# SBUF layout rework: the transposed cached key and the key output tile move into the k/v region, and an unused placeholder is dropped

A Trainium2 kernel in raw Bass, reviewed for correctness before it was run.

## The reference

~~~python
import math
import jax, jax.numpy as jnp
from jax import lax
import numpy as np
D_MODEL = 1024
BATCH = 1
SEQ = 128
DEPTH = 2
DEC_BATCH = 1
DEC_SEQ = 512
PAST_LEN = 128
GRID_W = 64
HEAD_DIM = 64
N_HEADS = 8
N_KV_HEADS = 2
GROUP = N_HEADS // N_KV_HEADS
ATTN_W = N_HEADS * HEAD_DIM
KV_W = N_KV_HEADS * HEAD_DIM
WINDOW = 128
BLOCK = 128
HY_W = 512
FILT_EMB = 33
FILT_BANDS = (FILT_EMB - 1) // 2
FILT_HIDDEN = 64
D_FF = 2816
CONV_W = 3
ROPE_BASE = 10000.0
LN_EPS = 1e-5
DEEPNORM_ALPHA = (2 * DEPTH) ** 0.25
DEEPNORM_BETA = (8 * DEPTH) ** -0.25
IN_COLS = ATTN_W + 2 * KV_W + 3 * HY_W + 2 * D_MODEL
SPLITS = [ATTN_W, ATTN_W + KV_W, ATTN_W + 2 * KV_W, ATTN_W + 2 * KV_W + 3 * HY_W,
          ATTN_W + 2 * KV_W + 3 * HY_W + D_MODEL]
kernel_name = 'hybrid_dit_swa_hyena_deepnorm_step'
def layer_norm(x, g, b):
    xf = x.astype(jnp.float32)
    mu = jnp.mean(xf, axis=-1, keepdims=True)
    var = jnp.mean(jnp.square(xf - mu), axis=-1, keepdims=True)
    y = (xf - mu) * lax.rsqrt(var + LN_EPS) * g.astype(jnp.float32) + b.astype(jnp.float32)
    return y.astype(x.dtype)
def centred_dwconv(x, w, b):
    L = x.shape[1]
    xp = jnp.pad(x, ((0, 0), (1, 1), (0, 0)))
    return xp[:, :L] * w[0] + xp[:, 1:L + 1] * w[1] + xp[:, 2:] * w[2] + b
def axial_rope(x):
    L = x.shape[1]
    rows = L // GRID_W
    r, col = jnp.meshgrid(jnp.arange(rows), jnp.arange(GRID_W), indexing='ij')
    pos = jnp.stack([r.reshape(-1), col.reshape(-1)], axis=-1).astype(jnp.float32)
    half = HEAD_DIM // 2
    inv_freq = 1.0 / (ROPE_BASE ** (jnp.arange(0, half, 2, dtype=jnp.float32) / half))
    ang = pos[:, :, None] * inv_freq
    ang = jnp.stack([ang, ang], axis=-2).reshape(L, HEAD_DIM)
    cos = jnp.cos(ang)[None, :, None, :]
    sin = jnp.sin(ang)[None, :, None, :]
    xf = x.astype(jnp.float32)
    xa = xf.reshape(x.shape[:-1] + (2, 2, HEAD_DIM // 4))
    rot = jnp.stack([-xa[..., 1, :], xa[..., 0, :]], axis=-2).reshape(x.shape)
    return (xf * cos + rot * sin).astype(x.dtype)
def softmax_with_sink(logits, sink):
    s = sink[None, :, :, None, None]
    m = jnp.maximum(jnp.max(logits, axis=-1, keepdims=True), s)
    e = jnp.exp(logits - m)
    return e / (jnp.sum(e, axis=-1, keepdims=True) + jnp.exp(s - m))
def context_attention(q, k, v, sink):
    B, Lc = q.shape[:2]
    nb = Lc // BLOCK
    qb = q.reshape(B, nb, BLOCK, N_KV_HEADS, GROUP, HEAD_DIM).transpose(1, 0, 2, 3, 4, 5)
    s_sink = sink.reshape(N_KV_HEADS, GROUP).astype(jnp.float32)
    kf = k.astype(jnp.float32)
    vf = v.astype(jnp.float32)
    scale = HEAD_DIM ** -0.5
    def one_block(qblk):
        logits = jnp.einsum('bqkgd,bskd->bkgqs', qblk.astype(jnp.float32), kf) * scale
        p = softmax_with_sink(logits, s_sink)
        return jnp.einsum('bkgqs,bskd->bqkgd', p, vf)
    out = lax.map(one_block, qb)
    return out.transpose(1, 0, 2, 3, 4, 5).reshape(B, Lc, ATTN_W).astype(q.dtype)
def latent_attention(q, k, v, k_ctx, v_ctx, sink):
    B, L = q.shape[:2]
    Lc = k_ctx.shape[1]
    nb = L // BLOCK
    span = BLOCK + 2 * WINDOW
    qb = q.reshape(B, nb, BLOCK, N_KV_HEADS, GROUP, HEAD_DIM).transpose(1, 0, 2, 3, 4, 5)
    kp = jnp.pad(k.astype(jnp.float32), ((0, 0), (WINDOW, WINDOW), (0, 0), (0, 0)))
    vp = jnp.pad(v.astype(jnp.float32), ((0, 0), (WINDOW, WINDOW), (0, 0), (0, 0)))
    kc = k_ctx.astype(jnp.float32)
    vc = v_ctx.astype(jnp.float32)
    s_sink = sink.reshape(N_KV_HEADS, GROUP).astype(jnp.float32)
    scale = HEAD_DIM ** -0.5
    def one_block(args):
        bi, qblk = args
        start = bi * BLOCK
        kb = lax.dynamic_slice_in_dim(kp, start, span, axis=1)
        vb = lax.dynamic_slice_in_dim(vp, start, span, axis=1)
        qpos = start + jnp.arange(BLOCK)
        kpos = start - WINDOW + jnp.arange(span)
        mask = (jnp.abs(qpos[:, None] - kpos[None, :]) <= WINDOW) & (kpos >= 0)[None, :] & (kpos < L)[None, :]
        qf = qblk.astype(jnp.float32)
        l_ctx = jnp.einsum('bqkgd,bskd->bkgqs', qf, kc) * scale
        l_band = jnp.einsum('bqkgd,bskd->bkgqs', qf, kb) * scale
        l_band = jnp.where(mask[None, None, None], l_band, -jnp.inf)
        p = softmax_with_sink(jnp.concatenate([l_ctx, l_band], axis=-1), s_sink)
        return (jnp.einsum('bkgqs,bskd->bqkgd', p[..., :Lc], vc)
                + jnp.einsum('bkgqs,bskd->bqkgd', p[..., Lc:], vb))
    out = lax.map(one_block, (jnp.arange(nb), qb))
    return out.transpose(1, 0, 2, 3, 4, 5).reshape(B, L, ATTN_W).astype(q.dtype)
def hyena_decay_rates():
    target = 1e-2
    max_decay = math.log(target) / 0.3
    min_decay = math.log(target) / 1.5
    return jnp.abs(jnp.linspace(min_decay, max_decay, HY_W, dtype=jnp.float32))
def hyena_filters(L, lp):
    t = jnp.linspace(0.0, 1.0, L, dtype=jnp.float32)[:, None]
    w = 2.0 * math.pi * jnp.arange(L, dtype=jnp.float32) / L
    f = jnp.linspace(1e-4, FILT_BANDS - 1, FILT_BANDS, dtype=jnp.float32)
    zr = w[:, None] * f[None, :]
    feats = jnp.concatenate([t, jnp.cos(zr), -jnp.sin(zr)], axis=-1)
    h = jnp.sin(lp['filt_freq1'].astype(jnp.float32) * (feats @ lp['filt_w1'].astype(jnp.float32) + lp['filt_b1'].astype(jnp.float32)))
    h = jnp.sin(lp['filt_freq2'].astype(jnp.float32) * (h @ lp['filt_w2'].astype(jnp.float32) + lp['filt_b2'].astype(jnp.float32)))
    h = (h @ lp['filt_w3'].astype(jnp.float32)).reshape(L, 2, HY_W)
    window = jnp.exp(-t * hyena_decay_rates()[None, :])
    return h * window[:, None, :]
def bidir_long_conv(u, h, bias):
    L, C = u.shape[1], u.shape[2]
    g = jnp.concatenate([h[:, 0], jnp.zeros((1, C), jnp.float32), h[:0:-1, 1]], axis=0)
    U = jnp.fft.rfft(u, n=2 * L, axis=1)
    G = jnp.fft.rfft(g, n=2 * L, axis=0)
    y = jnp.fft.irfft(U * G[None], n=2 * L, axis=1)[:, :L]
    return y + u * bias
def hyena_branch(z, lp):
    z = centred_dwconv(z, lp['hy_conv_w'], lp['hy_conv_b'])
    x0, x1, u = jnp.split(z, 3, axis=-1)
    h = hyena_filters(z.shape[1], lp)
    y = bidir_long_conv((x1 * u).astype(jnp.float32), h, lp['hy_bias'].astype(jnp.float32))
    return x0 * y.astype(z.dtype)
def conv_ffn(h, lp):
    gate, val = jnp.split(h @ lp['w_up'], 2, axis=-1)
    gate = centred_dwconv(gate, lp['ffn_conv_w'], lp['ffn_conv_b'])
    return (jax.nn.gelu(gate, approximate=False) * val) @ lp['w_down']
def trunk_layer(x, cond, lp, ctx_k=None, ctx_v=None):
    mod = jax.nn.silu(cond) @ lp['w_ada'] + lp['b_ada']
    sh1, sc1, g1, sh2, sc2, g2 = jnp.split(mod[:, None, :], 6, axis=-1)
    B, L, _ = x.shape
    h = x * (1.0 + sc1) + sh1
    q, k, v, z_hy, gate_a, gate_b = jnp.split(h @ lp['w_in'], SPLITS, axis=-1)
    q = q.reshape(B, L, N_HEADS, HEAD_DIM)
    k = k.reshape(B, L, N_KV_HEADS, HEAD_DIM)
    v = v.reshape(B, L, N_KV_HEADS, HEAD_DIM)
    if ctx_k is None:
        attn = context_attention(q, k, v, lp['attn_sink'])
    else:
        attn = latent_attention(axial_rope(q), axial_rope(k), v, ctx_k, ctx_v, lp['attn_sink'])
    hy = hyena_branch(z_hy, lp)
    merged = jax.nn.sigmoid(gate_a) * (attn @ lp['w_pa']) + jax.nn.sigmoid(gate_b) * (hy @ lp['w_pb'])
    x = layer_norm(DEEPNORM_ALPHA * x + g1 * (merged @ lp['w_out']), lp['ln1_g'], lp['ln1_b'])
    ffn = conv_ffn(x * (1.0 + sc2) + sh2, lp)
    x = layer_norm(DEEPNORM_ALPHA * x + g2 * ffn, lp['ln2_g'], lp['ln2_b'])
    return x, k, v
def setup_inputs(seed: int = 0) -> dict:
    key = jax.random.key(seed)
    ks = jax.random.split(key, 32)
    def nrm(k, shape, scale):
        return jax.random.normal(k, shape, jnp.float32) * scale
    return {
        'x_prompt': nrm(ks[0], (BATCH, SEQ, D_MODEL), 1.0),
        'x_sample': nrm(ks[1], (DEC_BATCH, DEC_SEQ, D_MODEL), 1.0),
        'cache_k': nrm(ks[2], (DEC_BATCH, DEPTH, PAST_LEN, N_KV_HEADS, HEAD_DIM), 1.0),
        'cache_v': nrm(ks[3], (DEC_BATCH, DEPTH, PAST_LEN, N_KV_HEADS, HEAD_DIM), 1.0),
        'c': nrm(ks[4], (DEC_BATCH, D_MODEL), 1.0),
        'c_ctx': nrm(ks[5], (D_MODEL,), 1.0),
        'w_ada': nrm(ks[6], (DEPTH, D_MODEL, 6 * D_MODEL), D_MODEL ** -0.5),
        'b_ada': nrm(ks[7], (DEPTH, 6 * D_MODEL), 0.01),
        'w_in': nrm(ks[8], (DEPTH, D_MODEL, IN_COLS), D_MODEL ** -0.5),
        'attn_sink': nrm(ks[9], (DEPTH, N_HEADS), 1.0),
        'hy_conv_w': nrm(ks[10], (DEPTH, CONV_W, 3 * HY_W), CONV_W ** -0.5),
        'hy_conv_b': nrm(ks[11], (DEPTH, 3 * HY_W), 0.01),
        'filt_w1': nrm(ks[12], (DEPTH, FILT_EMB, FILT_HIDDEN), FILT_EMB ** -0.5),
        'filt_b1': nrm(ks[13], (DEPTH, FILT_HIDDEN), 0.01),
        'filt_freq1': 1.0 + nrm(ks[14], (DEPTH, FILT_HIDDEN), 0.01),
        'filt_w2': nrm(ks[15], (DEPTH, FILT_HIDDEN, FILT_HIDDEN), FILT_HIDDEN ** -0.5),
        'filt_b2': nrm(ks[16], (DEPTH, FILT_HIDDEN), 0.01),
        'filt_freq2': 1.0 + nrm(ks[17], (DEPTH, FILT_HIDDEN), 0.01),
        'filt_w3': nrm(ks[18], (DEPTH, FILT_HIDDEN, 2 * HY_W), FILT_HIDDEN ** -0.5),
        'hy_bias': nrm(ks[19], (DEPTH, HY_W), 1.0),
        'w_pa': nrm(ks[20], (DEPTH, ATTN_W, D_MODEL), ATTN_W ** -0.5),
        'w_pb': nrm(ks[21], (DEPTH, HY_W, D_MODEL), HY_W ** -0.5),
        'w_out': nrm(ks[22], (DEPTH, D_MODEL, D_MODEL), D_MODEL ** -0.5 * DEEPNORM_BETA),
        'ln1_g': 1.0 + nrm(ks[23], (DEPTH, D_MODEL), 0.01),
        'ln1_b': nrm(ks[24], (DEPTH, D_MODEL), 0.01),
        'w_up': nrm(ks[25], (DEPTH, D_MODEL, 2 * D_FF), D_MODEL ** -0.5),
        'ffn_conv_w': nrm(ks[26], (DEPTH, CONV_W, D_FF), CONV_W ** -0.5),
        'ffn_conv_b': nrm(ks[27], (DEPTH, D_FF), 0.01),
        'w_down': nrm(ks[28], (DEPTH, D_FF, D_MODEL), D_FF ** -0.5 * DEEPNORM_BETA),
        'ln2_g': 1.0 + nrm(ks[29], (DEPTH, D_MODEL), 0.01),
        'ln2_b': nrm(ks[30], (DEPTH, D_MODEL), 0.01),
    }
def reference(x_prompt, x_sample, cache_k, cache_v, c, c_ctx, w_ada, b_ada, w_in, attn_sink,
              hy_conv_w, hy_conv_b, filt_w1, filt_b1, filt_freq1, filt_w2, filt_b2, filt_freq2,
              filt_w3, hy_bias, w_pa, w_pb, w_out, ln1_g, ln1_b, w_up, ffn_conv_w, ffn_conv_b,
              w_down, ln2_g, ln2_b):
    y_prompt = x_prompt
    y_sample = x_sample
    keys, values = [], []
    for l in range(DEPTH):
        lp = {
            'w_ada': w_ada[l], 'b_ada': b_ada[l], 'w_in': w_in[l], 'attn_sink': attn_sink[l],
            'hy_conv_w': hy_conv_w[l], 'hy_conv_b': hy_conv_b[l],
            'filt_w1': filt_w1[l], 'filt_b1': filt_b1[l], 'filt_freq1': filt_freq1[l],
            'filt_w2': filt_w2[l], 'filt_b2': filt_b2[l], 'filt_freq2': filt_freq2[l],
            'filt_w3': filt_w3[l], 'hy_bias': hy_bias[l],
            'w_pa': w_pa[l], 'w_pb': w_pb[l], 'w_out': w_out[l], 'ln1_g': ln1_g[l], 'ln1_b': ln1_b[l],
            'w_up': w_up[l], 'ffn_conv_w': ffn_conv_w[l], 'ffn_conv_b': ffn_conv_b[l],
            'w_down': w_down[l], 'ln2_g': ln2_g[l], 'ln2_b': ln2_b[l],
        }
        y_prompt, k_l, v_l = trunk_layer(y_prompt, c_ctx[None, :], lp)
        keys.append(k_l)
        values.append(v_l)
        y_sample, _, _ = trunk_layer(y_sample, c, lp, cache_k[:, l], cache_v[:, l])
    new_cache_k = jnp.stack(keys, axis=1)
    new_cache_v = jnp.stack(values, axis=1)
    return (y_prompt, y_sample, new_cache_k, new_cache_v)
_drawn_inputs = setup_inputs
def setup_inputs(seed=0):
    import zlib
    import numpy as np
    out = dict(_drawn_inputs(seed))
    spreads = {}
    factors = {'cache_k': 8.0,
     'cache_v': 7.622,
     'attn_sink': 8.0,
     'filt_freq1': 6.267,
     'filt_freq2': 3.875,
     'ln1_g': 3.356,
     'ln1_b': 2.882,
     'ffn_conv_b': 8.0,
     'ln2_g': 3.355,
     'ln2_b': 8.323}
    for name, (base, spread) in spreads.items():
        noise = np.random.default_rng([zlib.crc32(name.encode()), seed]).standard_normal(out[name].shape)
        drawn = base * np.exp(spread * noise) if base else spread * noise
        out[name] = __import__('jax').numpy.asarray(drawn.astype(out[name].dtype))
    for name, factor in factors.items():
        out[name] = (out[name] * factor).astype(out[name].dtype)
    return out
~~~

## The kernel before

This version passed the check below.

Parts that the change does not touch are left out, as marked.

~~~python
import math
from contextlib import ExitStack
import numpy as np
import concourse.bass as bass
from concourse import mybir
F32 = mybir.dt.float32
F32R = mybir.dt.float32r
BF16 = mybir.dt.bfloat16
ACT = mybir.ActivationFunctionType
ALU = mybir.AluOpType
P = 128
D_MODEL, DEPTH = 1024, 2
SEQ, DEC_SEQ, PAST = 128, 512, 128
HD, NH, NKV = 64, 8, 2
HY_W, D_FF = 512, 2816
ALPHA = (2 * DEPTH) ** 0.25
LN_EPS = 1e-5
KD = D_MODEL // P
NB = (SEQ + DEC_SEQ) // P
ROW = SEQ + DEC_SEQ + 4
HALF = ROW // 2
C0, L0 = 1, SEQ + 3
CTX, LAT = slice(C0, C0 + SEQ), slice(L0, L0 + DEC_SEQ)
NFF = D_FF // P
FH = NFF // 2
NHY = HY_W // P
CHUNK = 2048
ADA_STEPS = 6 * D_MODEL // 256
ADA_FIRST = 2 * D_MODEL // 256
ADA_GROUP = D_MODEL // 256
DOWN_W = FH * P
F0_BLOCKS, F1_BLOCKS = 14, 16
GEMM = ([("q", 0), ("q", 1), ("k", 0), ("v", 0)] + [("z", i) for i in range(6)]
        + [("F", 1), ("F", 0), ("I", 0), ("F", 1), ("I", 1)]
        + [x for m in range(KD) for x in (("gate", m), ("proj", m))]
        + [("out", i) for i in range(4)]
        + [("up", j) for j in range(FH)] + [("down", m) for m in range(KD)]
        + [("up", FH + j) for j in range(FH)] + [("down", KD + m) for m in range(KD)])
NG = len(GEMM)
WIDTH = {"q": 2048, "k": 1024, "v": 1024, "z": 2048, "gate": 2048, "proj": 1024, "out": 2048,
         "up": 2048, "down": DOWN_W}
WG = [g for g in range(NG) if GEMM[g][0] not in "FI"]
def width(g):
    kind, i = GEMM[g]
    if kind == "F":
        return (F0_BLOCKS, F1_BLOCKS)[i] * P
    return CHUNK if kind == "I" else WIDTH[kind]
def stream():
    order = [(0, "ada", s) for s in range(ADA_FIRST)]
    for layer in range(DEPTH):
        for g in range(NG):
            order.append((layer, "g", g))
            if layer == 0:
                order += [(to, "ada", s) for to, s in ADA_SLOTS.get(g - 1, [])]
    return order
def at_g(kind, i=0, nth=0):
    return [g for g in range(NG) if GEMM[g] == (kind, i)][nth]
ADA_LATER = [(0, s) for s in range(ADA_FIRST, ADA_STEPS)] + [(1, s) for s in range(ADA_STEPS)]
ADA_SLOTS = {}
_due = list(ADA_LATER)
for _m in range(KD):
    _n = 1 + _m % 2
    ADA_SLOTS[at_g("gate", _m)], _due = _due[:_n], _due[_n:]
for _g in ([at_g("up", _j) for _j in range(2, FH)] + [at_g("down", _m) for _m in range(KD)]
           + [at_g("up", _j) for _j in range(FH, 2 * FH)]):
    ADA_SLOTS[_g], _due = _due[:1], _due[1:]
assert not _due and DEPTH == 2
PAR = {}
NPAR = 0
for _name, _n in (("b_ada", 48), ("hy_w", 36), ("hy_b", 12), ("hy_bias", 4), ("ln1_g", 8),
                  ("ln1_b", 8), ("ln2_g", 8), ("ln2_b", 8), ("ff_w", 66), ("ff_b", 22),
                  ("sink", 8), ("cache_k", 128), ("cache_v", 128)):
    PAR[_name] = NPAR
    NPAR += _n
FEAT = 33
NT = 2 * (SEQ + DEC_SEQ)
PAIRS = 5
SH1, SC1, G1, SH2, SC2, G2 = (8 * _i for _i in range(6))
KEYS = [[("own", 0, 1)], [("lat", 0, 2), ("ctx", 0, 1)], [("ctx", 0, 1), ("lat", 0, 3)],
        [("ctx", 0, 1), ("lat", 1, 3)], [("ctx", 0, 1), ("lat", 2, 2)]]
MASK_AT = [0, 2, 0, 0, 0]
TWO_PI_PARTS = (6.28125, 0.0019350051879882812, 3.0199159819120541e-07)
MAGIC = 12582912.0
KV_SPACE = 3 * HY_W
EVENTS = dict(
    params_in=16, trig_in=16, w3_in=16, win_in=16 * 4, mod_done=6, w_hi=NG, w_split=NG,
    h_hi=5 * KD, h_ready=4 * KD, hg_ready=KD, x_scaled=2 * KD,
    qkv_mm=10, qkv_out=10, rot_mm=5, rot_out=5, vt_mm=2, vt_out=4,
    z_mm=12, z_raw=12, z_acc=12, z_out=12, xu_ready=4,
    qk_mm=40, qk_out=40, soft_m=5, exp_out=40,
    pt_mm=40, pt_act=20, pt_dve=20, pv_mm=40, osb_out=5, ot_mm=5, at_hi=5, at_lo=5,
    filt_mm=10, filt_out=10, gs_src=10, gs_hi=10, gs_ready=10, gsp_mm=10, gsp_out=10,
    ut_mm=5, ut_out=5, us_src=4, us_hi=9, us_ready=9, usp_mm=10, usp_out=10,
    y_src=10, y_hi=10, y_ready=10, cinv_mm=1, cinv_out=1, linv_mm=4, hy_src=4, hy_hi=4, hy_ready=4,
    gate_mm=16, gate_out=16, proj_mm=16, proj_out=16, m_src=8, m_hi=8, m_ready=8,
    out_mm=16, out_out=16, up_mm=48, up_raw=24, up_acc=24, up_taps=22, up_gelu=22, up_out=22,
    act_hi=22, act_ready=22, down_mm=32, down_out=32, sq_out=22, sum1_out=16, sum2_out=16,
    mean_mm=4, mean_sq=4, stat_mm=4, ln_var=4, ln_sqrt=4, ln_rstd=4, ln_mid=4 * KD, ln_norm=4 * KD,
    mod_ffn=1, pads_h=3, pads_at=1, kv_dma=32, dve_order=1, act_order=1, pool_order=1,
)
CREDIT = dict(w_split=2, down_mm=2, m_ready=1)
H_FFN, H_NEXT = 2 * KD, 4 * KD
def half(h):
    return slice(HALF * h, HALF * (h + 1))
def groups(h):
    return ((0, C0, C0 + SEQ), (1, L0, HALF)) if h == 0 else ((1, HALF, ROW - 1),)
def out_i(m, h):
    return 2 * m + 1 + h if m < 4 else m + 5 + 4 * h
def down_i(hf, m, h):
    return 16 * hf + (2 * m + 1 + h if hf == 0 or m < 6 else m + 7 + 2 * h)
def sq_i(w, m, h):
    if w == 0:
        return m + 1 + (4 * h if m >= 4 else 0)
    return 12 + m + 1 + (2 * h if m >= 6 else 0)
def sum_i(w, m, h):
    if w == 0:
        return m + (3 * h if m >= 4 else 0)
    return 9 + m + (h if m >= 6 else 0)
class Counts:
    def __init__(self, order):
        self.order = order
        self.layer, self.n = 0, {}
    def start(self, layer):
        self.layer = layer
    def raised(self, event):
        self.n[event] = self.n.get(event, 0) + 1
        return 1
    def slot_of(self, g):
        return (self.layer * NG + g) % 2
    def due(self, event, n):
        return self.layer * EVENTS[event] + CREDIT.get(event, 0) + n
    def prev(self, event, n):
        return (self.layer - 1) * EVENTS[event] + CREDIT.get(event, 0) + n
    def now(self, event):
        return CREDIT.get(event, 0) + self.n[event]
    def end(self):
        for e, n in self.n.items():
            assert e == self.order or n == DEPTH * EVENTS[e], (e, n, EVENTS[e])
def _program(nc, A):
    st = ExitStack()
    sem = {n: st.enter_context(nc.semaphore(n)) for n in EVENTS}
    for n in ("raw0", "raw1", "ada_mm", "row_first", "col_mm", "ada_t",
              "cond_rows_in", "cond_rows", "b_next_in", "cond_in", "x_in", "consts_in", "x_zero",
              "cond_ready", "mod_next", "aff_ffn", "aff_next", "x_norm", "x_tr", "x_row", "mlp_mm", "mlp_arg", "mlp_sin", "mlp_order", "mask_done",
              "y_mm", "y_out", "y_out_act", "y_dma"):
        sem[n] = st.enter_context(nc.semaphore(n))
    def sb(name, shape, dt=F32, where=st):
        return where.enter_context(nc.sbuf_tensor(name, shape, dt))
    x = sb("x", [P, KD, ROW])
    raw = [sb(f"w_raw{i}", [P, CHUNK]) for i in range(2)]
    whi = [sb(f"w_hi{i}", [P, CHUNK], F32R) for i in range(2)]
    wlo = [sb(f"w_lo{i}", [P, CHUNK], F32R) for i in range(2)]
    par = sb("par", [P, -(-NPAR // 16) * 16])
    ident = sb("ident", [P, P])
    rot = sb("rot", [P, P])
    ones = sb("ones", [P, P])
    mask = sb("mask", [P, 5 * P], BF16)
    h2T = sb("h2T", [P, NT])
    cs = sb("cs", [P, KD, 2])
    mod = sb("mod", [P, 48, 2])
    small = sb("small", [P, 128])
    crow = sb("cond_by_row", [P, 2, D_MODEL])
    with ExitStack() as s:
        trig = sb("trig", [P, 2, DEC_SEQ], F32, s)
    with ExitStack() as s:
        prod = sb("prod", [P, 2, HY_W], F32, s)
    with ExitStack() as s:
        hsrc = sb("h_src_rows", [P, 2, ROW], F32, s)
    with ExitStack() as s:
        sb("trig_space", [P, 2 * DEC_SEQ], F32, s)
        sb("mod_rows", [P, 2, P], F32, s)
    gates = sb("gates", [P, 2, ROW])
    with ExitStack() as s:
        rows0 = sb("mod_rows_first", [P, 4 * ADA_GROUP, P], F32, s)
        xin = sb("x_in", [P, NB, D_MODEL], F32, s)
        feat = sb("feat", [FEAT, NT], F32, s)
        mask_in = sb("mask_in", [P, 5 * P], F32, s)
        w1 = sb("w1", [FEAT, P], F32, s)
        w2 = sb("w2", [P, P], F32, s)
        h1T = sb("h1T", [P, NT], F32, s)
    with ExitStack() as s:
        yout = sb("y_rows", [P, NB, D_MODEL], F32, s)
    with ExitStack() as s:
        vhi = sb("v_hi", [P, 10, HY_W], F32R, s)
        vlo = sb("v_lo", [P, 10, HY_W], F32R, s)
    hhi = sb("h_hi", [P, KD, ROW], F32R)
    hlo = sb("h_lo", [P, KD, ROW], F32R)
    with ExitStack() as s:
        with ExitStack() as s2:
            q = sb("q", [P, 4, ROW], F32, s2)
        ath = sb("attn_hi", [P, 4, ROW], F32R, s)
        with ExitStack() as s2:
            k = sb("k", [P, 1, ROW], F32, s2)
            vtok = sb("v_tok", [P, NB, P], F32, s2)
        with ExitStack() as s2:
            send = sb("filter_sums_end", [P, 2, HY_W], F32, s2)
            dreg = sb("d_block", [P, HY_W], F32, s2)
        with ExitStack() as s2:
            us = sb("u_spec", [P, 2, HY_W], F32, s2)
            uctx = sb("u_context", [P, HY_W], F32, s2)
        sb("k_v_space", [P, KV_SPACE], F32, s)
        atl = sb("attn_lo", [P, 4, ROW], F32R, s)
        with ExitStack() as s2:
            mlpv = sb("mlp_vec", [P, 4], F32, s2)
            turns2 = sb("sine_turns", [P, HY_W], F32, s2)
        x0c = sb("x0c", [P, NHY, ROW], F32, s)
        xu = sb("xu", [P, NHY, ROW], F32, s)
        with ExitStack() as s2:
            sc = sb("scores", [P, NH, 4 * P], F32, s2)
            pt = sb("p_t", [P, 2, 4 * P], F32, s2)
            osb = sb("o_sb", [P, 4 * P], F32, s2)
            kcT = sb("kcT", [P, P], F32, s2)
            kout = sb("k_out", [P, P], F32, s2)
            zt = sb("z_rows", [P, 2, ROW], F32, s2)
            ca = sb("z_acc", [P, 2, ROW], F32, s2)
            w3 = sb("w3", [P, 2 * HY_W], F32, s2)
        with ExitStack() as s2:
            hyh = sb("hy_hi", [P, NHY, ROW], F32R, s2)
            hyl = sb("hy_lo", [P, NHY, ROW], F32R, s2)
        with ExitStack() as s2:
            gsp = sb("g_spec", [P, PAIRS, 2, HY_W], F32, s2)
            with ExitStack() as s3:
                filt = sb("filter_blocks", [P, 6, HY_W], F32, s3)
            with ExitStack() as s3:
                ureg = sb("u_blocks", [P, 4, HY_W], F32, s3)
                ufold = sb("u_fold", [P, 4, HY_W], F32, s3)
            yhi = sb("y_hi", [P, 2, 2, HY_W], F32R, s2)
            ylo = sb("y_lo", [P, 2, 2, HY_W], F32R, s2)
    with ExitStack() as s:
        sb("attn_space", [P, 4 * ROW], F32, s)
        with ExitStack() as s2:
            mlb = sb("merged_lo_end", [P, 2, ROW], F32R, s2)
        sb("k_v_space2", [P, KV_SPACE], F32, s)
        with ExitStack() as s2:
            m2_mid = sb("mean_squares", [P, ROW], F32, s2)
        sb("attn_lo_space", [P, 4 * ROW], F32, s)
        mhi = sb("merged_hi", [P, KD, ROW], F32R, s)
        sb("hy_space", [P, 8 * ROW], F32, s)
        mla = sb("merged_lo", [P, KD - 2, ROW], F32R, s)
    with ExitStack() as s:
        sums = sb("sums", [P, 2, ROW], F32, s)
        sq = sb("squares", [P, 2, ROW], F32, s)
        acth = sb("act_hi", [P, FH, ROW], F32R, s)
        actl = sb("act_lo", [P, FH, ROW], F32R, s)
        gz = sb("gate_rows", [P, 2, ROW], F32, s)
        ga = sb("gate_acc", [P, 2, ROW], F32, s)
        with ExitStack() as s2:
            sb("cond_space", [P, 2, D_MODEL], F32, s2)
        m2_last = sb("mean_squares_end", [P, ROW], F32, s)
    ssum = [filt[:, 0, :], filt[:, 1, :], send[:, 0, :], send[:, 1, :]]
    def mlo(d):
        return mla[:, d, :] if d < KD - 2 else mlb[:, d - KD + 2, :]
    gp = st.enter_context(nc.psum_tensor("gemm_psum", [P, 4, 512], F32))
    ax = st.enter_context(nc.psum_tensor("aux_psum", [P, 4, 512], F32))
    def y_banks(b):
        return (gp, ax)[b // 2 % 2][:, 2 * (b % 2):2 * (b % 2) + 2, :]
    def pair(i):
        return gp[:, 2 * (i % 2):2 * (i % 2) + 2, 0:HALF]
    mlp_bank = lambda lay, n: ax[:, (n + 1) % 3, :] if lay else (gp[:, 2, :], gp[:, 3, :], ax[:, 0, :])[n]
    ADA_AT = 384
    def two(row):
        return row.rearrange("p (a b) -> p a b", a=2)
    def tok(b):
        at = C0 if b == 0 else L0 + P * (b - 1)
        return slice(at, at + P)
    AG1, AG2 = small[:, 64:64 + 2 * KD], small[:, 64 + 2 * KD:64 + 4 * KD]
    scf = sc[:, :, :].rearrange("p a b -> p (a b)")
    vrow = scf[:, 0:ROW]
    parc = lambda name, i: par[:, PAR[name] + i:PAR[name] + i + 1]
    cache_k = par[:, PAR["cache_k"]:PAR["cache_k"] + P]
    cache_v = par[:, PAR["cache_v"]:PAR["cache_v"] + P]
    f32 = lambda ap: ap.bitcast(F32)
    TILES, last_read, n_of = [], [], {}
    for g, (kind, i) in enumerate(GEMM):
        for c in range({"F": 0, "I": 0, "k": 1, "v": 1, "down": 1}.get(kind, 2)):
            TILES.append((g, c))
            n = n_of[kind] = n_of.get(kind, 0) + 1
            last_read.append({
                "q": ("qkv_out", n + 4), "k": ("qkv_out", 9), "v": ("qkv_out", 10), "z": ("z_acc", n),
                "gate": ("gate_out", n), "proj": ("proj_out", n), "out": ("out_out", out_i(n - 1, 1)),
                "up": (("up_acc", (n + 1) // 2 + 2), ("up_out", n // 2))[c],
                "down": ("down_out", down_i((n - 1) // KD, (n - 1) % KD, 1))}[kind])
    n_of, chunk_done = {}, []
    for kind, i in GEMM:
        if kind in "FI":
            chunk_done.append(None)
        elif kind in "qkv":
            chunk_done.append(("qkv_mm", {"q": 6 + 2 * i, "k": 9, "v": 10}[kind]))
        elif kind == "out":
            chunk_done.append(("out_mm", out_i(2 * i + 1, 1)))
        elif kind == "up":
            chunk_done.append(("up_mm", 2 * i + 6))
        elif kind == "down":
            chunk_done.append(("down_mm", down_i(i // KD, i % KD, 1)))
        else:
            ev = kind + "_mm"
            n_of[ev] = n_of.get(ev, 0) + 2
            chunk_done.append((ev, n_of[ev]))
    gF = at_g("F", 1)
    STREAM = stream()
    STEP = {item: n for n, item in enumerate(STREAM)}
    chunk_done[gF:gF + 5] = [("gsp_mm", 4), ("cinv_mm", 1), ("linv_mm", 2), ("usp_mm", 10), ("linv_mm", 4)]
    G_V = [(0, 1), (2, 3), (4, 5), (6, 7, 8, 9), (6, 7, 8, 9)]
    U_V = [(0, 0)] + G_V[1:]
    GSP_PAIRS = [3, 4, 0, 1, 2]
    Y_SLOT = [0, 1, 0, 1, 0]
    GS_V = [0, 1, 6, 7, 8, 9, 2, 3, 4, 5]
    US_V = [6, 7, 8, 9, 0, 2, 3, 4, 5]
    key_blocks = [[(kd, f + i) for kd, f, m in ks for i in range(m)] for ks in KEYS]
    mm, tr = nc.tensor.matmul, nc.tensor.transpose
    block = st.enter_context(nc.Block())
    @block.sync
    def _(sp):
        lane = Counts(None)
        due = lane.due
        sp.dma_start(cs[:, :, :], A["cond"]).then_inc(sem["cond_in"], 16)
        for n, (L, what, i) in enumerate(STREAM):
            lane.start(L)
            if n == 2:
                sp.dma_start(ident[:, :], A["ident"]).then_inc(sem["x_in"], 16)
                sp.dma_start(xin[:, 0, :], A["x_prompt"][0]).then_inc(sem["x_in"], 16)
                sp.dma_start(xin[:, 1:NB, :], A["x_sample"][0].rearrange("(b p) d -> p b d", p=P))\
                    .then_inc(sem["x_in"], 16)
                for dst, src in ((feat, "feat"), (w1, "w1"), (w2, "w2"), (mlpv, "mlpv"), (rot, "rot"),
                                 (ones, "ones"), (mask_in, "mask")):
                    sp.dma_start(dst[:, :], A[src]).then_inc(sem["consts_in"], 16)
            if n >= 2:
                before = STREAM[n - 2]
                if before[1] == "ada" and before[0] == 0 and before[2] < ADA_FIRST:
                    sp.wait_ge(sem["ada_mm"], 2 * (before[2] + 1))
                elif before[1] == "ada":
                    sp.wait_ge(sem["ada_t"], 4 * (ADA_LATER.index((before[0], before[2])) + 1))
                else:
                    sp.wait_ge(sem["w_split"], NG * before[0] + CREDIT["w_split"] + before[2] + 1)
            if what == "ada":
                src, w = A["ada"][i] if L == 0 and i < ADA_FIRST else A["ada_t"][L, i], CHUNK
            elif GEMM[i][0] in "FI":
                src, w = A["".join(map(str, GEMM[i]))], width(i)
            else:
                src, w = A["w_" + GEMM[i][0]][L, GEMM[i][1]], width(i)
            sp.dma_start(raw[n % 2][:, 0:w], src).then_inc(sem[f"raw{n % 2}"], 16)
        for b in range(NB):
            sp.wait_ge(sem["y_out"], b + 1)
            sp.wait_ge(sem["y_out_act"], b + 1)
            dst = A["y_prompt"][0] if b == 0 else A["y_sample"][0, P * (b - 1):P * b, :]
            sp.dma_start(dst, yout[:, b, :]).then_inc(sem["y_dma"], 16)
        sp.wait_ge(sem["y_dma"], 16 * NB)
    @block.tensor
    def _(pe):
        pe.sem_inc(sem["down_mm"], CREDIT["down_mm"])
        def ada(t):
            n = STEP[(0, "ada", t // 2)]
            pe.wait_ge(sem[f"raw{n % 2}"], 16 * (n // 2 + 1))
            for kk in range(KD):
                last = mm(gp[0:2, t % 2, ADA_AT:ADA_AT + P], cs[:, kk, :],
                          raw[n % 2][:, P * (KD * (t % 2) + kk):P * (KD * (t % 2) + kk + 1)],
                          start=kk == 0, stop=kk == KD - 1)
            last.then_inc(sem["ada_mm"], 1)
        pe.wait_ge(sem["cond_ready"], 1)
        for t in range(4):
            if t >= 2:
                pe.wait_ge(sem["row_first"], t - 1)
            ada(t)
        pe.wait_ge(sem["x_in"], 16 * 3)
        for d in range(KD):
            if d >= 2:
                pe.wait_ge(sem["x_row"], 2 * (d - 1))
            for b in range(NB):
                o = ax[:, 2 * (d % 2), 0:P] if b == 0 else ax[:, 2 * (d % 2) + 1, P * (b - 1):P * b]
                last = tr(o, xin[:, b, P * d:P * (d + 1)], ident[:, :])
            last.then_inc(sem["x_tr"], 1)
        cols = [(0, 512), (512, 1024), (1024, NT)]
        pe.wait_ge(sem["consts_in"], 16 * 7)
        for n, (a, b) in enumerate(cols):
            if n == 2:
                pe.wait_ge(sem["x_row"], 16)
            mm(mlp_bank(0, n)[:, 0:b - a], w1[:, :], feat[:, a:b], start=True, stop=True).then_inc(sem["mlp_mm"], 1)
            for t in range(4 + 2 * n, 6 + 2 * n):
                pe.wait_ge(sem["row_first"], t - 1)
                ada(t)
        for t in range(10, 4 * ADA_GROUP):
            pe.wait_ge(sem["row_first"], t - 1)
            ada(t)
        for t in range(4 * ADA_GROUP):
            pe.wait_ge(sem["row_first"], t + 1)
            tr(ax[:, 3, 2 * t:2 * t + 2], rows0[0:2, t, :], ident[0:2, 0:2]).then_inc(sem["col_mm"], 1)
        for n, (a, b) in enumerate(cols):
            pe.wait_ge(sem["mlp_sin"], n + 1)
            mm(mlp_bank(1, n)[:, 0:b - a], w2[:, :], h1T[:, a:b], start=True, stop=True).then_inc(sem["mlp_mm"], 1)
        lane = Counts(None)
        due, raised, now, slot_of = lane.due, lane.raised, lane.now, lane.slot_of
        def tile(g, c, blocks, off, moving, event, ready=None):
            t = TILES.index((g, c))
            if t >= 2:
                ev, n = last_read[t - 2]
                pe.wait_ge(sem[ev], due(ev, n))
            s = slot_of(g)
            for kk in range(blocks):
                if ready:
                    ready(kk)
                for n, (w, lo) in enumerate(((whi[s], False), (whi[s], True), (wlo[s], False))):
                    for hf in range(2):
                        last = mm(gp[:, 2 * (t % 2) + hf, 0:HALF],
                                  w[:, off + P * kk:off + P * (kk + 1)],
                                  moving(kk, lo)[:, hf * HALF:(hf + 1) * HALF],
                                  start=kk == 0 and n == 0, stop=kk == blocks - 1 and n == 2)
            last.then_inc(sem[event], raised(event))
        def tile_half(g, c, blocks, off, moving, event, hf, ready=None):
            t, s = TILES.index((g, c)), slot_of(g)
            for kk in range(blocks):
                if ready:
                    ready(kk)
                for n, (w, lo) in enumerate(((whi[s], False), (whi[s], True), (wlo[s], False))):
                    last = mm(gp[:, 2 * (t % 2) + hf, 0:HALF],
                              w[:, off + P * kk:off + P * (kk + 1)], moving(kk, lo)[:, half(hf)],
                              start=kk == 0 and n == 0, stop=kk == blocks - 1 and n == 2)
            last.then_inc(sem[event], raised(event))
        def tile_both(g, c, blocks, off, moving, event, ready=None):
            t = TILES.index((g, c))
            if t >= 2:
                ev, n = last_read[t - 2]
                pe.wait_ge(sem[ev], due(ev, n))
            s = slot_of(g)
            for kk in range(blocks):
                if ready:
                    ready(kk)
                for n, (w, lo) in enumerate(((whi[s], False), (whi[s], True), (wlo[s], False))):
                    for hf in range(2):
                        last = mm(gp[:, 2 * (t % 2) + hf, 0:HALF],
                                  w[:, off + P * kk:off + P * (kk + 1)], moving(kk, lo)[:, half(hf)],
                                  start=kk == 0 and n == 0, stop=kk == blocks - 1 and n == 2)
                        if kk == blocks - 1 and n == 2:
                            last.then_inc(sem[event], raised(event))
        def opening(g0, event, banks, free, base, between):
            for hf in range(2):
                for p_ in range(2):
                    g = g0 + p_
                    s = slot_of(g)
                    if hf == 0:
                        pe.wait_ge(sem["w_split"], due("w_split", g + 1))
                    free(hf, p_)
                    for kk in range(KD):
                        if p_ == 0:
                            pe.wait_ge(sem["h_ready"], due("h_ready", base + KD * hf + kk + 1))
                        for c in range(2):
                            for n, (w, lo) in enumerate(((whi[s], False), (whi[s], True), (wlo[s], False))):
                                last = mm(banks(c, p_, hf), w[:, P * (KD * c + kk):P * (KD * c + kk + 1)],
                                          (hlo if lo else hhi)[:, kk, half(hf)],
# ... lines 449 to 476 left out
        def qk(b, n0, n1):
            for n in range(n0, n1):
# ... lines 479 to 486 left out
                for kd, f, m in KEYS[b]:
                    rhs = {"own": lambda: k[pr, 0, CTX], "ctx": lambda: kcT[pr, :],
                           "lat": lambda: k[pr, 0, L0 + P * f:L0 + P * (f + m)]}[kd]()
                    last = mm(ax[:, n % 4, at:at + P * m], q[pr, j, tok(b)], rhs, start=True, stop=True)
# ... lines 491 to 559 left out
        for L in range(DEPTH):
# ... lines 561 to 609 left out
            for n in range(10):
                if n >= 4:
                    pe.wait_ge(sem["filt_out"], due("filt_out", n - 3))
                at = P * n if n < 2 else (2 * P if n % 2 == 0 else 2 * P + DEC_SEQ) + P * (n // 2 - 1)
                mm(ax[:, n % 4, :], h2T[:, at:at + P], w3[:, HY_W * (n % 2):HY_W * (n % 2 + 1)],
                           start=True, stop=True).then_inc(sem["filt_mm"], raised("filt_mm"))
            pe.wait_ge(sem["filt_out"], due("filt_out", 10))
# ... lines 617 to 723 left out
    def _(act):
# ... lines 725 to 781 left out
        def mean_square(w, h):
            act.wait_ge(sem["mean_mm"], due("mean_mm", 2 * w + h + 1))
            run((m2_mid, m2_last)[w][:, half(h)], ax[:, h, 0:HALF], ACT.Square, scale=1 / D_MODEL)\
                .then_inc(sem["mean_sq"], raised("mean_sq"))
        def root_rows(w, h):
# ... lines 787 to 814 left out
        for L in range(DEPTH):
# ... lines 816 to 852 left out
            for i in range(6):
# ... lines 854 to 867 left out
                if i == 0:
# ... lines 869 to 871 left out
                    run(vtok[:, 0, :], ax[:, 2, 0:P], ACT.Copy).then_inc(sem["vt_out"], raised("vt_out"))
                    run(kcT[:, :], ax[:, 2, P:2 * P], ACT.Copy).then_inc(sem["vt_out"], raised("vt_out"))
                    run(kout[:, :], ax[:, 2, 2 * P:3 * P], ACT.Copy).then_inc(sem["vt_out"], raised("vt_out"))
                if i:
                    tpv(i - 1)
# ... lines 877 to 1046 left out
    def _(dve):
        lane = Counts("dve_order")
        due, raised, now, slot_of = lane.due, lane.raised, lane.now, lane.slot_of
        V = nc.vector
        TT, TS, STT = V.tensor_tensor, V.tensor_scalar, V.scalar_tensor_tensor
# ... lines 1052 to 1086 left out
        def ada_t(to, c):
# ... lines 1088 to 1090 left out
            for t in (2 * c, 2 * c + 1):
                for gr in range(2):
# ... lines 1093 to 1097 left out
                    V.tensor_tensor_reduce(out=ax[:, 2 * gr:2 * gr + 2, :].rearrange("p a b -> p (a b)"),
                                           in0=raw[n % 2][:, D_MODEL * (t % 2):D_MODEL * (t % 2 + 1)],
                                           in1=crow[:, gr, :], scale=1.0, scalar=0.0, op0=ALU.mult,
                                           op1=ALU.add, accum_out=dst).then_inc(sem["ada_t"], 1)
# ... lines 1102 to 1217 left out
        def sum2(w, m, h=None):
# ... lines 1219 to 1222 left out
            if m == 1:
                STT(sums[:, 1, cols_], sums[:, 1, cols_], LN_EPS * D_MODEL / P, sq[:, 1, cols_], ALU.add, ALU.add)\
                    .then_inc(sem["sum2_out"], raised("sum2_out"))
            else:
                TT(sums[:, 1, cols_], sums[:, 1, cols_], sq[:, m % 2, cols_], ALU.add).then_inc(sem["sum2_out"], raised("sum2_out"))
        def ln_rstd(w, h):
            dve.wait_ge(sem["stat_mm"], due("stat_mm", 2 * w + h + 1))
            dve.wait_ge(sem["mean_sq"], due("mean_sq", 2 * w + h + 1))
            r = ax[:, 2 + h, 0:HALF]
            STT(r, r, 1 / D_MODEL, (m2_mid, m2_last)[w][:, half(h)], ALU.mult, ALU.subtract)\
                .then_inc(sem["dve_order"], raised("dve_order"))
            dve.wait_ge(sem["dve_order"], now("dve_order"))
# ... lines 1235 to 1239 left out
        def centre(w, h, d):
            STT(x[:, d, half(h)], ax[:, h, 0:HALF], -1 / D_MODEL, x[:, d, half(h)], ALU.mult, ALU.add)\
                .then_inc(sem["ln_mid"], raised("ln_mid"))
        def ln_mul(w, h, d):
# ... lines 1244 to 1502 left out
    def _(pool):
        lane = Counts("pool_order")
        due, raised, now, slot_of = lane.due, lane.raised, lane.now, lane.slot_of
        G = nc.gpsimd
# ... lines 1507 to 1532 left out
        for L in range(DEPTH):
# ... lines 1534 to 1547 left out
            pool.wait_ge(sem["vt_out"], due("vt_out", 4))
            pool.dma_start(A["out_k"][L], kout[:, :]).then_inc(sem["kv_dma"], 16)
            pool.dma_start(A["out_v"][L], vtok[:, 0, :]).then_inc(sem["kv_dma"], 16)
            pool.wait_ge(sem["kv_dma"], 32 * (L + 1))
# ... lines 1552 to 1607 left out
def _dft_constants():
# ... lines 1609 to 1615 left out
    N, NC = 2 * DEC_SEQ, 2 * SEQ
# ... lines 1617 to 1649 left out
def _shape_constants():
# ... lines 1651 to 1660 left out
    pos = np.stack([np.repeat(np.arange(DEC_SEQ // 64), 64), np.tile(np.arange(64), DEC_SEQ // 64)])
    ang = pos.astype(np.float32)[:, None, :] * inv.astype(np.float32)[None, :, None]
    ang = np.tile(np.concatenate([ang, ang], axis=1).reshape(HD, DEC_SEQ), (2, 1))
# ... lines 1664 to 1668 left out
    def times(L):
# ... lines 1670 to 1673 left out
        feats = np.concatenate([t[:, None], np.cos(z), -np.sin(z)], axis=1).astype(np.float32)
        rates = np.abs(np.linspace(math.log(1e-2) / 1.5, math.log(1e-2) / 0.3, HY_W, dtype=np.float32))
        window = np.exp(-t[:, None] * rates[None, :]).astype(np.float32)
        back = (L - np.arange(L)) % L
# ... lines 1678 to 1688 left out
def _layouts(i):
    out = {}
    D = DEPTH
# ... lines 1692 to 1697 left out
    heads = [g * 4 + j for j in range(4) for g in range(2)]
    qw = qw.reshape(D, D_MODEL, NH, HD)[:, :, heads].reshape(D, D_MODEL, 512)
    out["w_q"] = chunks(qw, 2)
    out["w_k"], out["w_v"] = chunks(rest[..., 0:P], 1), chunks(rest[..., P:2 * P], 1)
    z = rest[..., 2 * P:2 * P + 3 * HY_W].reshape(D, D_MODEL, 12, P)
    order = [t for n in range(4) for t in (4 + n, 8 + n)] + [0, 1, 2, 3]
    out["w_z"] = chunks(z[:, :, order].reshape(D, D_MODEL, 12 * P), 2)
    ga = rest[..., 2 * P + 3 * HY_W:].reshape(D, D_MODEL, 2, KD, P)
    out["w_gate"] = chunks(ga.transpose(0, 1, 3, 2, 4).reshape(D, D_MODEL, 16 * P), 2)
    pa = np.asarray(i["w_pa"]).reshape(D, NH, HD, D_MODEL)[:, heads].reshape(D, 512, D_MODEL)
    out["w_proj"] = chunks(np.concatenate([pa, np.asarray(i["w_pb"])], axis=1), 1)
    out["w_out"] = chunks(np.asarray(i["w_out"]), 2)
    up = np.asarray(i["w_up"]).reshape(D, D_MODEL, 2, NFF, P).transpose(0, 1, 3, 2, 4)
    out["w_up"] = chunks(up.reshape(D, D_MODEL, 2 * D_FF), 2)
    down = np.asarray(i["w_down"]).reshape(D, 2, D_FF // 2, D_MODEL)
    out["w_down"] = np.ascontiguousarray(np.concatenate([chunks(down[:, 0], 1), chunks(down[:, 1], 1)], axis=1))
    w_ada = np.asarray(i["w_ada"])
    out["ada"] = chunks(w_ada[:1, :, :2 * D_MODEL], 2)[0]
    w_t = w_ada.transpose(0, 2, 1).reshape(D, ADA_STEPS, 2, P, D_MODEL)
    out["ada_t"] = np.ascontiguousarray(w_t.transpose(0, 1, 3, 2, 4)).reshape(D, ADA_STEPS, P, CHUNK)
    col = lambda v: np.asarray(v).reshape(D, -1, P).transpose(0, 2, 1)
# ... lines 1719 to 1726 left out
    c2 = np.stack([np.asarray(i["c_ctx"]), np.asarray(i["c"])[0]], axis=-1)
    out["cond_rows"] = np.ascontiguousarray(np.broadcast_to(c2.T, (P, 2, D_MODEL)))
    out["cond"] = np.ascontiguousarray(c2.reshape(KD, P, 2).transpose(1, 0, 2))
    hid = np.asarray(i["filt_w2"]).shape[1]
    out["w1"] = np.ascontiguousarray(np.concatenate(list(np.asarray(i["filt_w1"])), axis=1))
    w2 = np.zeros((P, P), np.float32)
    w3 = np.zeros((D, P, 2 * HY_W), np.float32)
    for l in range(D):
        w2[hid * l:hid * (l + 1), hid * l:hid * (l + 1)] = np.asarray(i["filt_w2"])[l]
# ... lines 1736 to 1741 left out
def kernel(**inputs):
    import concourse.bacc as bacc
    from concourse.bass_utils import run_bass_kernel_spmd
    nc = bacc.Bacc("TRN2", target_bir_lowering=False, num_devices=1, dynamic_dma_scratch_size=4096)
    arrays = {**_layouts(inputs), **_shape_constants()}
    A = {n: nc.dram_tensor("in_" + n, a.shape, mybir.dt.from_np(a.dtype), kind="ExternalInput").ap()
         for n, a in arrays.items()}
    outs = {"y_prompt": (1, SEQ, D_MODEL), "y_sample": (1, DEC_SEQ, D_MODEL),
            "out_k": (DEPTH, SEQ, NKV * HD), "out_v": (DEPTH, SEQ, NKV * HD)}
    for n, s in outs.items():
        A[n] = nc.dram_tensor("res_" + n, s, F32, kind="ExternalOutput").ap()
# ... lines 1753 to 1757 left out
~~~

## The change

The change shrinks the peak of the overlaid SBUF layout. `kcT` and `k_out` live no longer than `k` and `v_tok`, so they move out of the scores frame into the k/v frame, and `KV_SPACE` grows by 16 words to hold all four. The `cond_space` placeholder in the feed-forward frame goes, because the condition rows now have their own tensor `crow`. No instruction, semaphore or count is altered.

~~~diff
--- before.py
+++ after.py
@@ -80,9 +80,9 @@
         [("ctx", 0, 1), ("lat", 1, 3)], [("ctx", 0, 1), ("lat", 2, 2)]]
 MASK_AT = [0, 2, 0, 0, 0]
 TWO_PI_PARTS = (6.28125, 0.0019350051879882812, 3.0199159819120541e-07)
 MAGIC = 12582912.0
-KV_SPACE = 3 * HY_W
+KV_SPACE = 3 * HY_W + 16
 EVENTS = dict(
     params_in=16, trig_in=16, w3_in=16, win_in=16 * 4, mod_done=6, w_hi=NG, w_split=NG,
     h_hi=5 * KD, h_ready=4 * KD, hg_ready=KD, x_scaled=2 * KD,
     qkv_mm=10, qkv_out=10, rot_mm=5, rot_out=5, vt_mm=2, vt_out=4,
@@ -191,8 +191,10 @@
         ath = sb("attn_hi", [P, 4, ROW], F32R, s)
         with ExitStack() as s2:
             k = sb("k", [P, 1, ROW], F32, s2)
             vtok = sb("v_tok", [P, NB, P], F32, s2)
+            kcT = sb("kcT", [P, P], F32, s2)
+            kout = sb("k_out", [P, P], F32, s2)
         with ExitStack() as s2:
             send = sb("filter_sums_end", [P, 2, HY_W], F32, s2)
             dreg = sb("d_block", [P, HY_W], F32, s2)
         with ExitStack() as s2:
@@ -208,10 +210,8 @@
         with ExitStack() as s2:
             sc = sb("scores", [P, NH, 4 * P], F32, s2)
             pt = sb("p_t", [P, 2, 4 * P], F32, s2)
             osb = sb("o_sb", [P, 4 * P], F32, s2)
-            kcT = sb("kcT", [P, P], F32, s2)
-            kout = sb("k_out", [P, P], F32, s2)
             zt = sb("z_rows", [P, 2, ROW], F32, s2)
             ca = sb("z_acc", [P, 2, ROW], F32, s2)
             w3 = sb("w3", [P, 2 * HY_W], F32, s2)
         with ExitStack() as s2:
@@ -243,10 +243,8 @@
         acth = sb("act_hi", [P, FH, ROW], F32R, s)
         actl = sb("act_lo", [P, FH, ROW], F32R, s)
         gz = sb("gate_rows", [P, 2, ROW], F32, s)
         ga = sb("gate_acc", [P, 2, ROW], F32, s)
-        with ExitStack() as s2:
-            sb("cond_space", [P, 2, D_MODEL], F32, s2)
         m2_last = sb("mean_squares_end", [P, ROW], F32, s)
     ssum = [filt[:, 0, :], filt[:, 1, :], send[:, 0, :], send[:, 1, :]]
     def mlo(d):
         return mla[:, d, :] if d < KD - 2 else mlb[:, d - KD + 2, :]
~~~

## The check

The check is the build for the chip, then a run in the instruction-level simulator with its race detector on. The run must end, and the outputs must be finite and agree with the reference within bounds. The ways it can end:

A. it passes
B. a data race: two accesses to the same memory (SBUF, PSUM or DRAM) that nothing orders, a PSUM bank conflict among them
C. a semaphore race: a wait that different increments can meet, or an increment or clear that is not ordered with a wait and can change what the wait sees
D. deadlock or hang: instructions wait on each other for ever, whether the build finds the cycle, the simulator stops, or the run times out
E. NaN or inf turns up in an output or on the way
F. wrong values: finite, but they differ from the reference by more than the check allows
G. a read of memory that was never written or still holds another tile's data, or an access out of bounds
H. the build refuses the kernel: no space, an operand or instruction that the hardware rules do not allow, or a check of the builder such as low-precision accumulation
I. the chip stops the program with an error

## The review, before the run

No wait, increment or shape changes. The question is which tensors now share bytes and whether existing waits order them. Offsets are in fp32 words from the base of the overlaid frames, with ROW = 644, assuming 32-byte allocation steps.

**Size of the k/v frame.** `k` takes 648 padded, `v_tok` 640, `kcT` 128 and `k_out` 128, which is 1544. `KV_SPACE` is 1552. With 64-byte steps the four would take exactly 1552. `attn_lo` therefore does not touch them. `k_v_space2` uses the same constant, so `merged_hi` still lies over `x0c`/`xu` as before.

**Peak.** The attention frame ends near 21088 (`w3`), the merge frame near 20872 and the feed-forward frame near 19972. The old peak was about 21376, from `cond_space`. Nothing reads `cond_space`, and `m2_last` started at the same place after its release. There is no space failure.

**`kcT` (3864–3992) against `dreg` and `uctx` (3600–4112).** This overlap is new. ACT writes `kcT` at `i == 0`, and PE reads it in `qk` for blocks 1 to 4. `dreg` already covered `v_tok` blocks 3 and 4, which the last PV matmuls read. Any `dreg` writer therefore already had to follow block 4's PV, and that follows block 4's `qk` on PE. Safe.

**`k_out` (3992–4120) against `dreg` and `uctx`.** This place deserves the least trust. The reader is the DMA `pool.dma_start(A["out_k"][L], kout[:, :])`. Formerly `k_out` lay under `filt[1]`; now the first writer over it may be `dreg`, possibly earlier in the filter phase.

Pool executes `pool.wait_ge(sem["kv_dma"], 32 * (L + 1))` directly after the two DMAs: 32 per layer, matching two increments of 16. All later Pool work follows the read. After that wait Pool probably loads `w3`. PE needs `w3` before it reaches the filter matmuls, which would order any filter-phase writer after the DMA. `send[:, 1]` already overlapped `v_tok[:, 0]`, which the sibling DMA reads. The Pool body is not shown, so this link is inferred.

**Layer 1 rewriting `kcT` and `k_out`.** The bytes held `acth[2]` in layer 0. PE reads that in the down products, before the transposes ACT waits for. `v_tok[:, 0]` has the same relation to `acth[1]`. `m2_mid` starts at 4128 and is clear.

**`z_rows`, `z_acc`, `w3` move down by 240 net.**
- `zt` is 17488–18776, directly after `osb`, with no overlap.
- `ca` is 18776–20064. `filt` is 16976–20048, so `filt[3]` now meets `ca[0]` and `filt[4]` meets `ca[1]`. Earlier `filt[2]` already met both `zt` slots and `filt[5]` met both `ca` slots, so filter writes already needed the whole z stage finished.
- `w3` is 20064–21088. The filter products read it while `filt` is written; 16 words separate them.
- `w3` clears `m2_last` (about 19972) and `ylo` slot 0 (20048). It still overlaps `ylo` slot 1 and `ufold[2:4]`, as before.
- `w3` now touches `mla[4]` as well as `mla[5]`. Every out product reads both, so a layer 1 load that waits for the out stage covers both.

**Frames against one another.** The 16-word shift applies equally to the attention and merge frames. Against the unshifted feed-forward frame, `m2_mid` still meets only `acth[2]` and `acth[3]`. `gz`, `ga` and `m2_last` are finished with before the next layer's z rows are written.

**Values, uninitialised reads, build.** Both tiles keep shape, dtype and partitions, and each is fully written by ACT before use. The Python names are bound before the engine closures use them. There is no numeric change and no new wait that could deadlock.

Chances: A 76%, B 16%, C 1%, D 1%, E 1%, F 2%, G 1%, H 2%, I 0%.
Forecast: A

## The result

The version passed the check. It also gave the right result on a Trainium2 chip.

## An earlier try

An earlier version of this change failed with a data race:

~~~text
RaceCondition: Single-core race (core 0)
WRITE(k_out) without proper synchronization with prior op WRITE(attn_lo) which is Pool instruction #32, but this WRITE is only synchronized with Pool instructions through #26.
Prior Instruction I-19668 :  PL Memset out=[dt.float32@attn_lo_set:[[2576, 128], [644, 4]]] mode=Const constant=0  update:S[pool_order]++1
Current Instruction I-14438 : ACT Activation out=[dt.float32@k_out_set:[[128, 128], [1, 128]]] in=[dt.float32@aux_psum_set+1280:[[2048, 128], [1, 128]], 0, 1, 0] func=ActivationFunctionType.Copy  update:S[vt_out]++1
~~~

From that version to this one:

~~~diff
--- before.py
+++ after.py
@@ -75,19 +75,19 @@
 FEAT = 33
 NT = 2 * (SEQ + DEC_SEQ)
 PAIRS = 5
 SH1, SC1, G1, SH2, SC2, G2 = (8 * _i for _i in range(6))
 KEYS = [[("own", 0, 1)], [("lat", 0, 2), ("ctx", 0, 1)], [("ctx", 0, 1), ("lat", 0, 3)],
         [("ctx", 0, 1), ("lat", 1, 3)], [("ctx", 0, 1), ("lat", 2, 2)]]
 MASK_AT = [0, 2, 0, 0, 0]
 TWO_PI_PARTS = (6.28125, 0.0019350051879882812, 3.0199159819120541e-07)
 MAGIC = 12582912.0
-KV_SPACE = 3 * HY_W
+KV_SPACE = 3 * HY_W + 16
 EVENTS = dict(
     params_in=16, trig_in=16, w3_in=16, win_in=16 * 4, mod_done=6, w_hi=NG, w_split=NG,
     h_hi=5 * KD, h_ready=4 * KD, hg_ready=KD, x_scaled=2 * KD,
     qkv_mm=10, qkv_out=10, rot_mm=5, rot_out=5, vt_mm=2, vt_out=4,
     z_mm=12, z_raw=12, z_acc=12, z_out=12, xu_ready=4,
     qk_mm=40, qk_out=40, soft_m=5, exp_out=40,
     pt_mm=40, pt_act=20, pt_dve=20, pv_mm=40, osb_out=5, ot_mm=5, at_hi=5, at_lo=5,
     filt_mm=10, filt_out=10, gs_src=10, gs_hi=10, gs_ready=10, gsp_mm=10, gsp_out=10,
     ut_mm=5, ut_out=5, us_src=4, us_hi=9, us_ready=9, usp_mm=10, usp_out=10,
~~~

## Which parts matter

Each of these was run through the same check:

- the change without its part at lines 84 to 84 (from `KV_SPACE = 3 * HY_W`) of the kernel before: failed with a data race ("RaceCondition: Single-core race (core 0) / WRITE(k_out) without proper synchronization with prior op WRITE(attn_lo) which is Pool instruction #32, but this WRITE is only synchronized with Pool instructions through #26. / Prior Instruction I-19668 :  PL Memset out=[dt.float32@attn_lo_set:[[2576, 128], [644, 4]]] mode=Const constant=0  update:S[pool_order]++1")
- the change without its part at lines 212 to 213 (from `kcT = sb("kcT", [P, P], F32, s2)`) of the kernel before: was refused by the build ("ValueError: Tensor name 'kcT' already used (TensorDebugInfo(tensor_name='kcT', format='NC', shape=VecI64([128, 128]))) /   line 1753, in kernel: _program(nc, A) /   line 214, in _program: kcT = sb("kcT", [P, P], F32, s2)")

## Why

The change alters no instruction. It alters which tensors share SBUF words, so the pass rests on the sizes in the k/v frame and on waits that already existed.

**The end of the frame against `attn_lo`.** This is the place the runs decide. Count fp32 words from the base of the attention frame, with ROW = 644 and 32-byte (8-word) allocation steps assumed.

| Tensor | Words |
|---|---|
| `attn_hi` | 0–2576 |
| `k` | 2576–3224, padded |
| `v_tok` | 3224–3864 |
| `kcT` | 3864–3992 |
| `k_out` | 3992–4120 |

`attn_lo` starts at 2576 + `KV_SPACE`. With the old `KV_SPACE = 3 * HY_W` that is 4112, so the last 8 columns of `k_out` would lie on the first words of `attn_lo`. With `3 * HY_W + 16` it is 4128, and the two are disjoint. Even without padding the four tiles take 1540 words, 4 more than 1536.

The earlier try had the old constant and failed with a data race, and so did the change run without that one line. The prior write was a Pool memset of `attn_lo`, pattern `[[2576, 128], [644, 4]]`. With no offset printed, it covers word 0 of each of the four rows. The first of those words is 4112, which is column 120 of `k_out`.

The later write was the ACT copy into `k_out`, synchronized with Pool only "through #26", while the memset was "#32". No wait had been needed there while the tensors were disjoint. The extra 16 words remove the overlap rather than add an order.

**The old size.** `3 * HY_W` equals the other tenants of the frame: `filter_sums_end` (1024) plus `d_block` (512), and `u_spec` plus `u_context`. It did not cover the enlarged k/v group. The constant also sizes `k_v_space2`, so both frames shift by the same 16 words. Changing only one of them was not run.

**`k_out` and `kcT` under `d_block` and `u_context`.** These span 3600–4112, so `kcT` and all but the last 8 columns of `k_out` lie beneath them. For the output DMA, Pool runs `pool.wait_ge(sem["kv_dma"], 32 * (L + 1))` after two increments of 16. The total is therefore met only when both DMAs have finished. For `kcT`, `d_block` already lay over `v_tok` blocks 3 and 4, which are used as late in attention. The writers over these words are in lines left out above. The passing run shows that the race detector found no unordered pair, but not which wait orders them.

**The shifted tail.** `z_rows`, `z_acc` and `w3` move down by a net 240 words, giving new overlaps such as `filter_blocks` 3 with `z_acc`. The passing run covers these as well, again without naming the order.

**The rest of the edit.** Keeping the old `kcT` and `k_out` lines beside the new ones was refused: "Tensor name 'kcT' already used". `cond_space` was bound to no name, and `m2_last` was allocated after its release, so its address does not depend on it. Restoring only `cond_space` was not run.

## On a chip

The version also gave the right result on a Trainium2 chip, so nothing is left open for that run. In general the Trainium skill ("Trainium Architecture — The Big Picture") calls unsynchronized concurrent access to the same memory a real hazard. One right result on a chip is therefore weaker evidence of ordering than the race detector's pass.

## The review in hindsight

The forecast was right. The deciding step was the sum in "Size of the k/v frame": 1544 words against 1552, with 1552 also checked for 64-byte steps, and "`attn_lo` therefore does not touch them". The left-out run confirms that this boundary carries the change.

The review named `k_out` against `dreg` and `uctx` as the place of least trust, which was fair, since the Pool body is not shown. It settled the `attn_lo` edge by a correct size check, which leaves a margin of 8 words. It did not set 1544 against the old 1536, which would have shown an 8-word overlap without the new constant. The inference through Pool's `kv_dma` wait was marked as an inference, and the pass is consistent with it.

## What to carry to other kernels

When a tensor moves into a hand-laid overlay region, add up the padded sizes of every group of tenants and compare the largest sum with the placeholder that reserves the region. A constant sized for one group can be a few words short for another. An overlap of a few columns can be enough for a data race, because the existing waits need not order the neighbour's instructions against the newcomer's. Remove the old allocation in the same edit, since a second allocation under the same name was refused here by the build.
